# A change to a kernel

A Trainium2 kernel in raw Bass. Each change is traced through the code before it is run; then its result is given, and at the end why.

## The inputs

From the reference program:

~~~python
D_MODEL = 1024
BATCH = 1
SEQ = 1024
DEPTH = 2
DEC_BATCH = 8
DEC_SEQ = 1
PAST_LEN = 4096
PAGE_SIZE = 128
HEAD_DIM = 64
A_WIDTH = D_MODEL // 2
CONV_W = 3
B_HEADS = (D_MODEL // 2) // HEAD_DIM
B_KV_HEADS = 2
SWA_WINDOW = 128
C_WIDTH = D_MODEL // 2
POOL_WINDOWS = (2, 4, 8, 16)
POOL_GROUPS = len(POOL_WINDOWS)
POOL_GC = C_WIDTH // POOL_GROUPS
POOL_PAD = max(POOL_WINDOWS) - 1
D_HEADS = (D_MODEL // 2) // HEAD_DIM
DIL_PATTERNS = ((128, 1), (512, 4), (2048, 16))
DIL_MAX_WINDOW = max(w for w, _ in DIL_PATTERNS)
MEM_LEN = 256
CA_HEADS = 4
CA_HEAD_DIM = D_MODEL // CA_HEADS
FFN_HIDDEN = -(-8 * D_MODEL // (3 * 256)) * 256
N_EVEN = (DEPTH + 1) // 2
N_ODD = DEPTH // 2
EVEN_IN = 3 * A_WIDTH + (B_HEADS + 2 * B_KV_HEADS) * HEAD_DIM
EVEN_SPLITS = (A_WIDTH, 2 * A_WIDTH, 3 * A_WIDTH, 3 * A_WIDTH + B_HEADS * HEAD_DIM,
               3 * A_WIDTH + (B_HEADS + B_KV_HEADS) * HEAD_DIM)
EVEN_MIX = A_WIDTH + B_HEADS * HEAD_DIM
RMS_EPS = 1e-6
~~~

The reference program's inputs, by name, type and shape:

~~~text
x_prompt: float32 [1, 1024, 1024]
x_sample: float32 [8, 1, 1024]
mem_prompt: float32 [1, 256, 1024]
cache_conv: float32 [1, 8, 2, 512]
cache_swa_k: float32 [1, 8, 128, 2, 64]
cache_swa_v: float32 [1, 8, 128, 2, 64]
state_pool: float32 [1, 8, 15, 512]
cache_dil_k: float32 [1, 8, 2048, 8, 64]
cache_dil_v: float32 [1, 8, 2048, 8, 64]
cache_mem_k: float32 [2, 8, 256, 4, 256]
cache_mem_v: float32 [2, 8, 256, 4, 256]
norm_mix: float32 [2, 1024]
norm_ca: float32 [2, 1024]
norm_mem: float32 [2, 1024]
norm_ffn: float32 [2, 1024]
norm_final: float32 [1024]
w_in_even: float32 [1, 1024, 2304]
conv_w: float32 [1, 3, 512]
sinks: float32 [1, 8]
w_out_even: float32 [1, 1024, 1024]
w_in_odd: float32 [1, 1024, 2048]
pool_w: float32 [1, 4, 128, 128]
pool_scale: float32 [1, 512]
w_out_odd: float32 [1, 1024, 1024]
w_ca_q: float32 [2, 1024, 1024]
w_ca_kv: float32 [2, 1024, 2048]
w_ca_o: float32 [2, 1024, 1024]
w_ffn_in: float32 [2, 1024, 5632]
w_ffn_out: float32 [2, 2816, 1024]
~~~

## The kernel

This version passes the check below. Parts that the changes do not touch are left out, as marked.

~~~python
from contextlib import ExitStack
import numpy as np
import concourse.bass as bass
from concourse import mybir
F32 = mybir.dt.float32
F32R = mybir.dt.float32r
ALU = mybir.AluOpType
ACT = mybir.ActivationFunctionType
AX_X = mybir.AxisListType.X
P = 128
D = 1024
SEQ = 1024
BATCH_S = 8
TOK = SEQ + BATCH_S
CH = D // P
TILE = TOK // 3
TILES = [(0, TILE), (TILE, 2 * TILE), (2 * TILE, TOK)]
MEM = 256
# ... lines 19 to 23 left out
PAIRS = 4
CA_HEADS = 4
# ... lines 26 to 31 left out
QB = SEQ // P
GAINS = ["mix0", "mix1", "ca0", "ca1", "mem0", "mem1", "ffn0", "ffn1", "final"]
STASH = 22
JOBS = {"swa": [(qb, (0, 1)) for qb in reversed(range(QB))],
# ... lines 36 to 38 left out
PIECES = [(qb, 4 * part, min(4, qb + 1 - 4 * part), part == 0, 4 * part + 4 > qb)
# ... lines 40 to 71 left out
def tile_plan(name):
    three = lambda who: [(b, who) for b in range(3)]
    if name == "kv0":
        return three("dve") * 2
    if name == "att0":
# ... lines 77 to 84 stand in the diff
    if name.startswith("ffnend"):
        return pair + three("dve") * 8
# ... lines 87 to 95 left out
def job_events(n):
    return {e: n for e in ("scored", "peaked", "biased", "exped", "inverted", "normed", "turned", "turned_in",
                           "mixed", "mixed_out")} | {"drawn": 1, "redrawn": 1}
# ... lines 99 to 101 left out
def phases():
# ... lines 103 to 105 left out
    for l in range(2):
# ... lines 107 to 111 left out
        else:
# ... lines 113 to 115 left out
            for i in range(PAIRS):
                out.append((f"att1_{i}", 1, 3 if i < PAIRS - 1 else 2,
                            {"q_spread": 1, "v_turned": 1, "v_ready": 1, "scored": n + 1, "peaked": n + 1,
                             "biased": len(BIAS_ORDER), "exped": n + 1, "summed_up": QB - 4, "inverted": QB + 1, "normed": 1,
                             "turned": sum(HALVES), "turned_in": sum(HALVES), "mixed": sum(HALVES), "spread": QB, "laid": QB, "scaled": QB, "drawn": 1,
                             "redrawn": 1, "mixed_out": 1}))
# ... lines 122 to 128 stand in the diff
                                                      "combo_lo": len(LO_ORDER)}))
        hidden = {"hid_done": 3, "hid_hi": 4, "hid_lo": 4}
# ... lines 131 to 141 left out
    for i, (name, turns, units, events) in enumerate(out):
# ... lines 143 to 145 left out
            events |= {"tile_done": len(plan), "freed_dve": len(plan)}
# ... lines 147 to 150 left out
PHASES = phases()
# ... lines 152 to 154 left out
def at(event, phase, turn=0, k=0):
    base = CREDIT.get(event, 0)
    for name, turns, _, events in PHASES:
        per = events.get(event, 0)
        if name == phase:
            return turn * per + (base + k)
        base += turns * per
    raise KeyError(phase)
def chunk_ready(source):
    def value(t, k):
        if source.startswith("into_mix0"):
            return at("lo_ready", source, 0, CH * t + k + 1)
        if source.startswith("into"):
            return at("lo_ready", source, 0, 12 * (k // 4) + 4 * t + 4) if k % 4 == 0 else None
        if "out" in source:
            return at("lo_ready", source, 3, 3 + t + 1) if k == 0 else None
        return at("lo_ready", source, 0, 4 * t + k // 2 + 1) if k % 2 == 0 else None
    return value
def bank_wait(phase, turn, p):
    plan = tile_plan(phase)
    bank = plan[p][0]
    before = [j for j in range(p - 1, -1, -1) if plan[j][0] == bank]
    wrap = not before
    j = before[0] if before else max(i for i in range(len(plan)) if plan[i][0] == bank)
    who = plan[j][1]
    done = sum(w == who for _, w in plan[:j + 1])
    total = sum(w == who for _, w in plan)
    return f"freed_{who}", at(f"freed_{who}", phase, turn, done - (total if wrap else 0))
def pairs_ahead(phase, turn=0):
    units = {name: n for name, _, n, _ in PHASES}
    ahead = sum(turns * units for name, turns, units, _ in PHASES[:[p[0] for p in PHASES].index(phase)])
    return turn * (units[phase] // 2) + ahead // 2
def first_slot(phase):
    return sum(turns * units for name, turns, units, _ in PHASES[:[p[0] for p in PHASES].index(phase)]) % 2
# ... lines 189 to 192 left out
def scoring(kind):
    jobs = list(range(len(JOBS[kind])))
    return jobs[:SAMPLE_AT[kind]] + ["sample"] + jobs[SAMPLE_AT[kind]:]
def order_s(kind, job):
    return scoring(kind).index(job)
def groups(kind, emptying=False):
# ... lines 199 to 209 left out
def pipeline(kind, emptying=False):
# ... lines 211 to 222 left out
def heads_view(buf, kind, job, rows=P):
# ... lines 224 to 227 left out
def slot_value(layer, crossing, turn, part=0):
    base, per = (0, 1) if layer == 0 else (8, 1) if crossing else (4, 2)
    return turn * (16 * per) + 16 * (base + part + 1)
def stored_before(layer, crossing, turn, part=0):
    base, per = (1, 1) if layer == 0 else (9, 1) if crossing else (5, 2)
    return turn * (16 * per) + 16 * (base + part)
KV_STORES = 16 * 13
ATT0_LOADS = 16 * 5
DVE_BASE = 1
CONV_STEPS = 6
DVE_PER_TURN = CONV_STEPS
CROSS_STEP = [DVE_BASE + PAIRS * DVE_PER_TURN + 1]
# ... lines 240 to 242 left out
def program(nc, dram):
    ctx = ExitStack()
    with ctx:
# ... lines 246 to 258 left out
        w_hi = place("w_hi", [P, 2, D], F32R)
        w_lo = place("w_lo", [P, 2, D], F32R)
        ident = place("ident", [P, P])
# ... lines 262 to 268 left out
        rs = place("rs", [P, TOK])
# ... lines 270 to 272 left out
        places = {}
        def over(*items, start=None):
            at_, out = start or region, []
            for name, shape, dt in items:
                places[name] = at_
                out.append(place(name, shape, dt, offset=at_))
                at_ += -(-int(np.prod(shape[1:])) * 4 // 32) * 32
            return out
# ... lines 281 to 306 left out
        (_, pool_u, pool_a, pool_b, pool_d, pool_hist, pool_w, pool_rcp, pool_gain, pool_s) = over(
            ("mix1_", [P, CH, TOK], F32), ("pool_u", [P, POOL_PAD + TOK], F32), ("pool_a", [P, POOL_PAD + SEQ], F32),
            ("pool_b", [P, POOL_PAD + SEQ], F32), ("pool_d", [P, 2, TOK], F32),
            ("pool_hist", [P, 4, BATCH_S, POOL_PAD], F32), ("pool_w", [P, 4, P], F32), ("pool_rcp", [P, 4, 16], F32),
            ("pool_gain", [P, 4], F32), ("pool_s", [P, 2, BATCH_S], F32))
        g_hi, g_lo, mem_hi, mem_lo, ptc, qdc = over(
# ... lines 313 to 316 left out
        mem_sum = over(("mem_sum", [P, MEM], F32), start=places["ptc"])[0]
        ones = over(("ones", [P, P], F32), start=places["qdc"])[0]
        mixc, kv_slotc, qc, kc, vnatc, pc_ring, psc, mem_rs = over_h(
# ... lines 320 to 328 stand in the diff
            ("c23", [P, 20, HALF], F32R), ("c2_early", [P, 8, HALF], F32R))
        c0, c1, w_sum, rs_ca = over_h(
# ... lines 331 to 336 left out
        def combination(kind, kp, name):
            part = "hi" if kind in ("hi", "above") else "lo"
# ... lines 339 to 347 left out
        lin3 = ctx.enter_context(nc.psum_tensor("linear", [P, 3 * 512], F32))
        lin = [lin3[:, 512 * i:512 * i + 512] for i in range(3)]
        ps_s = ctx.enter_context(nc.psum_tensor("ps_scores", [P, 1024], F32))
        ps_t = ctx.enter_context(nc.psum_tensor("ps_turned", [P, 1024], F32))
        ps_o = ctx.enter_context(nc.psum_tensor("ps_mixed", [P, 512], F32))
# ... lines 353 to 360 left out
        sem = {n: ctx.enter_context(nc.semaphore(n)) for n in names}
        gate_sem = {n: ctx.enter_context(nc.semaphore(f"passed_{n}")) for n in ("pe", "act", "dve", "pool")}
        dve_step = ctx.enter_context(nc.semaphore("dve_step"))
        landed = [ctx.enter_context(nc.semaphore(f"unit_landed{i}")) for i in range(2)]
        loads = {n: ctx.enter_context(nc.semaphore(f"load_{n}")) for n in
                 ("x00", "x01", "x1", "x2", "consts", "att0", "pool1", "att1", "mem0", "mem1", "k_slot", "v_slot", "mask1")}
        consts_set = ctx.enter_context(nc.semaphore("consts_set"))
        stored = {n: ctx.enter_context(nc.semaphore(f"stored_{n}")) for n in ("k", "v", "u", "y", "past")}
        block = ctx.enter_context(nc.Block())
        def flat(ap):
            return ap if len(ap.shape) == 2 else ap.rearrange("p a n -> p (a n)")
        INTO = {}
# ... lines 373 to 377 left out
        def _(sp):
# ... lines 379 to 386 left out
                    sp.wait_ge(sem["unit_split"], 2 * i + (s + 1))
# ... lines 388 to 405 left out
                        pool.wait_ge(sem["unit_started"], started + s)
# ... lines 407 to 432 left out
                            pool.wait_ge(sem["unit_started"], at("unit_started", ph, i))
# ... lines 434 to 461 left out
                pool.sem_inc(sem["unit_split"], 1)
# ... lines 463 to 465 left out
                pool.sem_inc(sem["unit_split"], 1)
# ... lines 467 to 483 left out
        def _(pe):
            def past_waits():
                pe.sem_inc(gate_sem["pe"], 1)
# ... lines 487 to 490 left out
            def sums_after(phase):
                for t in range(3):
                    sums(t, at("added", phase, 3, 3 + t + 1))
            def enter(phase):
                pe.wait_ge(sem["freed_dve"], at("freed_dve", phase))
# ... lines 496 to 501 left out
                        pe.wait_ge(sem["unit_split"], second_half)
# ... lines 503 to 507 left out
                            mm.then_inc(sem["unit_started"], 1)
                mm.then_inc(sem["tile_done"], 1)
            def unit(phase, turn, u, p, tiles, hi, lo, ready=None, after=None, slot=None, pause=None):
                pe.wait_ge(sem["half_split"], at("half_split", phase, turn, u + 1))
                for t, (a, b) in enumerate(tiles):
                    bank = tile_plan(phase)[p][0]
                    name, value = bank_wait(phase, turn, p)
                    pe.wait_ge(sem[name], value)
                    passes(lin[bank][:, 0:b - a], u % 2 if slot is None else slot,
                           [(slice(P * k, P * k + P), hi[:, k, a:b], lo[:, k, a:b]) for k in range(CH)],
                           unit_first=(t == 0), ready=ready and (lambda k: ready(t, k)),
                           second_half=at("unit_split", phase, turn, u + 1) if t == 0 else None,
                           pause=pause and (lambda: pause(t)))
                    if after:
                        after(t)
                    p += 1
                return p
            def turn_values(phase, turn, k, v, n, new):
                pe.wait_ge(sem[n[0]], n[1])
                pe.wait_ge(sem["mixed_out"], at("mixed_out", *new))
                for b in range(QB):
                    pe.transpose(ps_t[:, P * b:P * b + P], v[:, P * b:P * b + P], ident[:])
                pe.transpose(ps_o[0:BATCH_S, 0:P], v[:, SEQ:TOK], ident[:]).then_inc(sem["v_turned"], 1)
# ... lines 531 to 544 left out
                            pe.wait_ge(sem["q_spread"], at("q_spread", phase, turn, part + 1))
# ... lines 546 to 577 left out
                            pe.wait_ge(sem["v_ready"], at("v_ready", "kv0" if kind == "swa" else phase,
                                                          0 if kind == "swa" else turn, 1 if kind == "swa" else part + 1))
                            pe.wait_ge(sem["mixed_out"], at("mixed_out", phase, turn, jobs_before))
# ... lines 581 to 595 left out
                        pe.wait_ge(sem["drawn"], at("drawn", phase, turn, part + 1))
# ... lines 597 to 599 left out
                        mm.then_inc(sem["redrawn"], 1)
# ... lines 601 to 603 left out
                            pe.wait_ge(sem["drawn"], at("drawn", phase, turn, part + 1))
                        pe.wait_ge(sem["mixed_out"], at("mixed_out", phase, turn, jobs_before + min(t - jobs_before, n - 1)))
# ... lines 606 to 638 left out
            def attention(phase, turn, kind, *args, **kw):
                step = attention_step(phase, turn, kind, *args, **kw)
                for what, job in pipeline(kind):
                    step(what, job)
# ... lines 643 to 648 left out
            def ca_out(l):
# ... lines 650 to 655 left out
                for p in range(6):
                    t, u = p // 2, p % 2
                    a, b = TILES[t]
                    if t == 0:
                        pe.wait_ge(sem["half_split"], at("half_split", ph, 3, u + 1))
                    name, value = bank_wait(ph, 3, p)
                    pe.wait_ge(sem[name], value)
                    passes(lin[tile_plan(ph)[p][0]][:, 0:b - a], u,
# ... lines 664 to 696 stand in the diff
                        pe.wait_ge(sem["block_split"], at("block_split", ph, i, 7 * m + b + 1))
                        for t in range(2):
                            bank = PAIR_BANKS[b][t]
                            if b in OPENING and m == 0:
                                pe.wait_ge(sem["freed_dve"], at("freed_dve", ph, i, {7: -9, 0: -2, 3: -3, 4: -2, 5: -1, 6: 0}[bank]))
                            else:
                                pe.wait_ge(sem["freed_dve"], bank_wait(ph, i, p)[1])
# ... lines 704 to 715 left out
                            mm.then_inc(sem["tile_done"], 1)
# ... lines 717 to 721 left out
                    pe.wait_ge(sem["half_split"], at("half_split", ph, i, u + 1))
# ... lines 723 to 766 left out
                        pe.wait_ge(sem["freed_dve"], at("freed_dve", "att0", i, 3))
# ... lines 768 to 804 left out
                        pe.wait_ge(sem["q_spread"], at("q_spread", ph, 0, 1))
# ... lines 806 to 813 left out
                        pe.wait_ge(sem["freed_dve"], at("freed_dve", ph, 0, 5 if k == 0 else 6))
# ... lines 815 to 823 left out
                        pe.wait_ge(sem["v_ready"], at("v_ready", ph, 0, 1))
# ... lines 825 to 871 left out
                def step(what, k):
                    past_waits()
                    if what == "S":
                        score(k)
                    elif what == "T":
                        turn(k)
                    elif what == "V":
                        mix(k)
                    else:
                        pe.wait_ge(sem["drawn"], at("drawn", ph, 0, 1))
                        for b in range(2):
                            mm = pe.transpose(ps_t[:, P * b:P * b + P], drawn1[:, P * b:P * b + P], ident[:])
                        mm.then_inc(sem["redrawn"], 1)
                return step
            last = None
            for i in range(PAIRS):
# ... lines 888 to 901 left out
                p = unit(ph, 0, 0, 0, TILES, h_hi, h_lo, slot=slot, pause=lambda t: drain(2 * t + 1),
                         after=lambda t: drain(2 * t + 2))
                p = unit(ph, 0, 1, p, TILES, h_hi, h_lo, slot=1 - slot, pause=lambda t: key(2 * t + 1),
                         after=lambda t: key(2 * t + 2))
                if i < PAIRS - 1:
                    unit(ph, 0, 2, p, TILES, h_hi, h_lo, slot=slot, pause=lambda t: fill(2 * t + 1),
                         after=lambda t: fill(2 * t + 2))
# ... lines 909 to 911 left out
                last = step
# ... lines 913 to 920 left out
        def _(act):
            def past_waits():
                act.sem_inc(gate_sem["act"], 1)
            def copy(out, in_, **kw):
                return act.activation(out, in_, ACT.Copy, **kw)
            def roots(name, banks=sum_banks):
                for t, (a, b) in enumerate(TILES):
                    act.wait_ge(sem["summed"], at("summed", name, 0, t + 1))
                    act.activation(rs[:, a:b], banks[t][:, 0:b - a], ACT.Sqrt, bias=eps[:, 0:1], scale=1.0 / D
                                   ).then_inc(sem["rooted"], 1)
            def follow(source, turn, k, n, a, b, sq=None, banks=sq_banks):
                g, hi, _ = INTO[source]
# ... lines 933 to 936 left out
                past_waits()
                act.activation(banks[k % 2][:, 0:b - a] if sq is None else sq, flat(xs), ACT.Square
                               ).then_inc(sem["squared"], 1)
                if hi is not None:
                    copy(flat(hi[:, n, a:b]), flat(xs), scale=gain).then_inc(sem["hi_ready"], 1)
            def follow_turn(phase, i):
                for p in range(6):
                    act.wait_ge(sem["freed_dve"], at("freed_dve", phase, i, p + 1))
                    follow(phase, i, p, bass.ds(2 * i + p // 3, 1), *TILES[p % 3])
            def split(phase, mix, before, hi):
                act.wait_ge(sem["mixed_out"], at("mixed_out", phase))
                act.wait_ge(sem["freed_dve"], at("freed_dve", phase))
                act.wait_ge(sem["tile_done"], at("tile_done", phase))
                for t, (a, b) in enumerate(TILES):
                    for q in range(4):
                        c = slice(2 * q, 2 * q + 2)
                        copy(hi[:, c, a:b], mix[:, c, a:b]).then_inc(sem["hi_ready"], 1)
                act.wait_ge(sem["lo_ready"], at("lo_ready", phase, 0, 12))
            def values_in(vnat, vnew, phase, turn, k):
# ... lines 956 to 962 stand in the diff
                nkb = {"swa": 1, "mem": 2}[kind]
                wide = 512 if kind == "mem" else 256
                for g, group in enumerate(groups(kind, emptying=True)):
# ... lines 966 to 971 stand in the diff
                            act.wait_ge(sem["biased"], at("biased", phase, turn, s + 1))
                            if kind == "mem" and job != "sample" and job >= 2:
# ... lines 974 to 989 left out
                                                    accum_out=den[0:m, c:c + 1])
                            mm.then_inc(sem["exped"], 1)
# ... lines 992 to 999 stand in the diff
                                mm = copy(pt[:, 0:P * nkb], ps_t[:, 0:P * nkb])
                                if kind != "mem":
                                    mm = copy(pt[0:BATCH_S, P * nkb:P * nkb + P], ps_t[0:BATCH_S, P * nkb:P * nkb + P])
# ... lines 1003 to 1005 left out
                        elif what == "R":
                            act.wait_ge(sem["redrawn"], at("redrawn", phase, turn, part + 1))
                            past_waits()
# ... lines 1009 to 1018 left out
                            mm.then_inc(sem["mixed_out"], 1)
                        elif job == "sample":
                            act.wait_ge(sem["mixed"], at("mixed", phase, turn, t + 1))
                            past_waits()
                            copy(drawn[:, 0:wide], ps_o[:, 0:wide]).then_inc(sem["drawn"], 1)
                        else:
                            act.wait_ge(sem["mixed"], at("mixed", phase, turn, t + 1))
                            past_waits()
# ... lines 1027 to 1029 left out
                            else:
                                qb, heads = JOBS[kind][job]
                                r, r_end = HEAD * heads[0], HEAD * (heads[-1] + 1)
                                mm = copy(mix[r:r_end, bass.ds(chunk, 1), P * qb:P * qb + P],
# ... lines 1034 to 1055 stand in the diff
                        copy(combination("hi", kp, name), combination("val", kp, name)).then_inc(sem["combo_hi"], 1)
                def made(n):
                    act.wait_ge(sem["t_made"], at("t_made", f"norm_ffn{l}", 0, n))
                def square(i, p):
                    act.wait_ge(sem["freed_dve"], at("freed_dve", f"caout{l}", i, p + 1))
# ... lines 1061 to 1093 left out
                            act.wait_ge(sem["freed_dve"], at("freed_dve", ph, i, p + 6))
# ... lines 1095 to 1100 left out
                        act.wait_ge(sem["freed_dve"], at("freed_dve", ph, i, 6))
# ... lines 1102 to 1111 left out
                            act.wait_ge(sem["unit_started"], at("unit_started", ph, i, plain))
# ... lines 1113 to 1144 left out
                act.wait_ge(sem["tile_done"], at("tile_done", ph, 0, 14))
# ... lines 1146 to 1149 left out
                            act.wait_ge(sem["freed_dve"], at("freed_dve", ph, 0, 14 + k + 1))
# ... lines 1151 to 1171 left out
            act.wait_ge(sem["freed_dve"], at("freed_dve", "kv0", 0, 6))
# ... lines 1173 to 1175 left out
            with act.Fori(0, PAIRS) as i:
                def store_conv():
                    act.wait_ge(sem["freed_dve"], at("freed_dve", "att0", i, 9))
                    act.dma_start(dram["conv_out"][bass.ds(i, 1)].rearrange("a p n -> p (a n)"), conv_u[:, SEQ:2 + TOK]
                                  ).then_inc(stored["u"], 16)
                attention("att0", i, "swa", mix0, i + 4, p0, pt0, ps0, drawn0, store=store_conv)
            def out_and_memory(l, mix):
                ph = f"norm_ca{l}"
                act.wait_ge(sem["mixed_out"], at("mixed_out", f"split{l}"))
                act.wait_ge(sem["freed_dve"], at("freed_dve", f"split{l}"))
                act.dma_start(mem_raw[:], dram["mem"]).then_inc(loads[f"mem{l}"], 16)
                split(f"split{l}", mix, f"att{l}", h_hi)
                act.wait_ge(loads[f"mem{l}"], 16)
# ... lines 1189 to 1192 left out
                for i in range(4):
                    follow_turn(f"out{l}", i)
                    if i < 2:
                        act.wait_ge(sem["mem_added"], at("mem_added", ph, 0, i))
                        mem_squares(i)
                        for c in range(4 * i, 4 * i + 4):
# ... lines 1199 to 1207 stand in the diff
            act.wait_ge(sem["added"], at("added", "into_mix1", 0, 24))
            for dst, name in ((pool_hist, "pool_hist"), (pool_w, "pool_w"), (pool_rcp, "pool_rcp"), (pool_gain, "pool_gain")):
                act.dma_start(dst[:], dram[name]).then_inc(loads["pool1"], 16)
            act.wait_ge(loads["pool1"], 64)
# ... lines 1212 to 1216 left out
            for g in range(4):
                act.wait_ge(sem["freed_dve"], at("freed_dve", "pool1", 0, 3 * g + 3))
                act.dma_start(dram["pool_out"][g], pool_u[:, SEQ:POOL_PAD + TOK]).then_inc(stored["u"], 16)
# ... lines 1220 to 1222 left out
            act.wait_ge(stored["u"], 16 * (PAIRS + 5))
            act.wait_ge(sem["pooled_out"], at("pooled_out", "pool1", 0, 12))
            act.dma_start(mask1[:], dram["mask1"]).then_inc(loads["att1"], 16)
            act.dma_start(smask1[:], dram["smask1"]).then_inc(loads["att1"], 16)
            def load_slot(i, name, event):
                act.dma_start(kv_slot1[:, :], dram[name][i]).then_inc(loads[event], 16)
            def dilated(i):
                ph = f"att1_{i}"
                def exponential(k):
# ... lines 1232 to 1237 left out
                    qb, kb, nb, opens, _ = PIECES[k]
# ... lines 1239 to 1246 left out
                def step(what, k):
# ... lines 1248 to 1252 left out
                            act.wait_ge(sem["freed_dve"], at("freed_dve", ph, 0, 9))
                            act.dma_start(dram["dil_v_out"][i + 1], v1[:, :]).then_inc(stored["v"], 16)
                    elif what == "T":
                        done = halves_until(k)
# ... lines 1257 to 1272 left out
                        copy(drawn1[:, 0:256], ps_o[:, 0:256]).then_inc(sem["drawn"], 1)
# ... lines 1274 to 1276 left out
                        act.wait_ge(sem["redrawn"], at("redrawn", ph, 0, 1))
# ... lines 1278 to 1281 left out
                        mm.then_inc(sem["mixed_out"], 1)
                return step
            load_slot(0, "dil_k", "k_slot")
            act.wait_ge(sem["freed_dve"], at("freed_dve", "att1pre", 0, 3))
# ... lines 1286 to 1294 left out
                act.wait_ge(sem["freed_dve"], at("freed_dve", ph, 0, 6))
# ... lines 1296 to 1317 left out
        def _(dve):
            steps = [0]
            def past_waits():
                dve.sem_inc(gate_sem["dve"], 1)
# ... lines 1322 to 1329 left out
                dve.wait_ge(sem["squared"], at("squared", source, turn, k + 1))
# ... lines 1331 to 1339 left out
            def inverse_tile(name, t):
                a, b = TILES[t]
                dve.wait_ge(sem["rooted"], at("rooted", name, 0, t + 1))
                dve.reciprocal(rs[:, a:b], rs[:, a:b]).then_inc(sem["rsqrted"], 1)
                dve.wait_ge(sem["rsqrted"], at("rsqrted", name, 0, t + 1))
            def inverse(name):
                for t in range(3):
                    inverse_tile(name, t)
# ... lines 1348 to 1354 left out
            def empty(phase, turn, p, out, factor, w=TILE):
                dve.wait_ge(sem["tile_done"], at("tile_done", phase, turn, p + 1))
                dve.tensor_tensor(out, lin[tile_plan(phase)[p][0]][:, 0:w], factor, ALU.mult).then_inc(sem["freed_dve"], 1)
# ... lines 1358 to 1368 left out
            def attention_ops(phase, turn, kind, p, ps, mask, smask, part=0):
# ... lines 1370 to 1403 left out
                def normalise(job):
                    s, o = before + order_s(kind, job), order_s(kind, job) % 2
                    m = P
                    heads = (0,) if job == "sample" else JOBS[kind][job][1]
                    c = slice(2 * o, 2 * o + len(heads))
                    dve.wait_ge(sem["exped"], at("exped", phase, turn, s + 1))
                    total = den
                    if kind == "swa":
                        dve.tensor_tensor(peak[0:m, c], den[0:m, c], sink_exp[0:m, c], ALU.add).then_inc(sem["sunk"], 1)
                        dve.wait_ge(sem["sunk"], at("sunk", phase, turn, s + 1))
                        total = peak
                    dve.reciprocal(inv[0:m, c], total[0:m, c]).then_inc(sem["inverted"], 1)
                    dve.wait_ge(sem["inverted"], at("inverted", phase, turn, s + 1))
                    if job == "sample" and kind != "mem":
                        w = ps.shape[1]
                        dve.tensor_scalar(sel[kind][:], token_mask[:], ps[:, w - 1:w], inv[0:m, c], ALU.mult, ALU.mult)
                        op = dve.tensor_scalar(ps[:, 0:w - 1], ps[:, 0:w - 1], inv[0:m, c], None, ALU.mult)
                    else:
                        for u in range(len(heads)):
                            dst = place_of(job, u)
                            op = dve.tensor_scalar(dst, dst, inv[0:m, 2 * o + u:2 * o + u + 1], None, ALU.mult)
                    op.then_inc(sem["normed"], 1)
                return bias_of, normalise
            def attention(phase, turn, kind, p, ps, mask, smask, part=0):
                bias_of, normalise = attention_ops(phase, turn, kind, p, ps, mask, smask, part)
                jobs = scoring(kind)
                bias_of(jobs[0])
                for last, job in zip(jobs, jobs[1:]):
                    bias_of(job)
                    normalise(last)
                normalise(jobs[-1])
            def spread(q, qd, ph, turn, part, at_freed):
                dve.wait_ge(sem["freed_dve"], at_freed)
                past_waits()
                cols = qd[:, :, :].rearrange("p b n -> p (b n)")
# ... lines 1439 to 1465 stand in the diff
                zero(f"norm_ffn{l}")
                combine(l)
# ... lines 1468 to 1741 left out
            with dve.Fori(0, PAIRS) as i:
                def step(k):
                    dve.wait_ge(dve_step, i * DVE_PER_TURN + (DVE_BASE + k))
# ... lines 1745 to 1755 left out
                for position in range(2 * FILL_TILES + 1):
# ... lines 1757 to 1787 left out
                    if position == 13:
                        dve.scalar_tensor_tensor(conv_t[:, 0:SEQ], conv_u[:, 1:SEQ + 1], cur[:, 1:2], conv_t[:, 0:SEQ],
                                                 ALU.mult, ALU.add)
                        dve.scalar_tensor_tensor(conv_t[:, SEQ:TOK], past(1), cur[:, 1:2], conv_t[:, SEQ:TOK], ALU.mult, ALU.add
                                                 ).then_inc(dve_step, 1)
                        step(4)
            def out_and_memory(l, mix):
                ph = f"norm_ca{l}"
                dve.wait_ge(sem["mixed_out"], at("mixed_out", f"split{l}"))
# ... lines 1797 to 1799 left out
                for i in range(4):
                    linear_turn(f"out{l}", i)
                    if i < 2:
# ... lines 1803 to 1805 left out
                        dve.wait_ge(sem["mem_hi"], at("mem_hi", ph, 0, i + 1))
                        for c in range(4 * i, 4 * i + 4):
                            op = dve.scalar_tensor_tensor(mem_lo[:, c, :], mem_raw[:, c, :], gains[:, g, c:c + 1],
                                                          mem_hi[:, c, :].bitcast(F32), ALU.mult, ALU.subtract)
                        op.then_inc(sem["mem_lo"], 1)
# ... lines 1811 to 1817 stand in the diff
            out_and_memory(0, mix0)
            cross(0)
            ffn(0)
            dve.wait_ge(loads["pool1"], 64)
            steps[0] = POOL_STEP
            def chained(op):
                steps[0] += 1
                op.then_inc(dve_step, 1)
                dve.wait_ge(dve_step, steps[0])
            chained(dve.memset(pool_u[:, 0:POOL_PAD], 0.0))
            for g, w in enumerate(POOL_WINDOWS):
                if g:
                    dve.wait_ge(sem["delta_ready"], at("delta_ready", "pool1", 0, g))
                    dve.wait_ge(stored["u"], 16 * (PAIRS + g + 1))
# ... lines 1832 to 1914 left out
                def step(what, k):
                    if what == "S":
                        peaks(k)
                    elif what == "T" and k != "sample" and PIECES[k][4]:
                        invert(k)
                    elif what == "V" and k != "sample" and PIECES[k][4]:
                        scale(k)
                    if (what, k) == ("S", 9):
                        invert("sample")
                return step
            last = None
            for i in range(PAIRS):
# ... lines 1927 to 1955 left out
                last = step
# ... lines 1957 to 1969 left out
def unit_list(i):
    def into(w, cols):
        return np.ascontiguousarray(w[:, cols].reshape(CH, P, P).transpose(1, 0, 2).reshape(P, D))
    def block(w, n):
        return into(w, slice(P * n, P * n + P))
# ... lines 1975 to 1977 left out
    units = []
    pair_cols = [np.r_[HEAD * c:HEAD * c + HEAD, HEAD * (4 + c):HEAD * (4 + c) + HEAD] for c in range(PAIRS)]
    for l in range(2):
# ... lines 1981 to 1988 left out
        else:
# ... lines 1990 to 1992 left out
            for c in range(PAIRS):
                units += [block(w[:, 512:], c), block(w[:, 1024:], c)]
                if c < PAIRS - 1:
                    units.append(block(w[:, 1536:], c + 1))
# ... lines 1997 to 2005 stand in the diff
        for s in range(FFN_STEPS):
            units += [paired(wi[:, FFN:], 2 * s), paired(wi[:, FFN:], 2 * s + 1)]
# ... lines 2008 to 2066 left out
OUTS = {"y": (P, CH, TOK), "conv_past": (BATCH_S, 512), "pool_past": (BATCH_S, 14, 512), "swa_k_out": (P, P + BATCH_S),
# ... lines 2068 to 2093 left out
~~~

## The check

Each version is built for the chip and then run in the instruction-level simulator with its race detector on. The run must end, and the outputs must be finite and agree with the reference within bounds. A version can fail by a data race, a semaphore race, a deadlock, NaN or inf, wrong values, a read of memory that it has not written, or a refusal by the build. The simulator fills memory that was never written with NaN and refuses most reads of bytes that still belong to an earlier tile.

## Change 1, to the kernel above

~~~diff
--- before.py
+++ after.py
@@ -77,8 +77,10 @@
         return [(b, "dve") for b in (0, 1)] * 6
     if name.startswith("out") or name.startswith("caout"):
         return three("dve") * 2
+    if name.startswith("crosspre"):
+        return [(2, "dve")]
     if name.startswith("cross"):
-        return [(b, "dve") for b in (0, 1, 2, 0, 1, 2, 0, 1, 2, 0)]
+        return [(b, "dve") for b in (0, 1, 2, 0, 1, 2, 0, 1, 2, 2)][:9 if name.endswith("_3") else 10]
     pair = [(b, "dve") for banks in PAIR_BANKS for b in banks]
     if name.startswith("ffnpre"):
         return pair
@@ -122,7 +124,10 @@
         out.append((f"split{l}", 1, 0, {"hi_ready": 12, "lo_ready": 12}))
         out.append((f"out{l}", 4, 2, tiles(6)))
         out.append((f"norm_ca{l}", 1, 0, PER_NORM | MEM_NORM))
-        out.append((f"cross{l}", CA_HEADS, 6, job_events(len(JOBS["mem"]) + 1) | {"q_spread": 1, "v_turned": 1, "v_ready": 1}))
+        out.append((f"crosspre{l}", 1, 1, {}))
+        for h in range(CA_HEADS):
+            out.append((f"cross{l}_{h}", 1, 6 if h < CA_HEADS - 1 else 5,
+                        job_events(len(JOBS["mem"]) + 1) | {"q_spread": 1, "v_turned": 1, "v_ready": 1}))
         out.append((f"casplit{l}", 1, 0, {"hi_ready": 12, "lo_ready": 12}))
         out.append((f"caout{l}", 4, 2, {"squared": 6, "added": 6}))
         out.append((f"norm_ffn{l}", 1, 0, PER_NORM | {"root_scaled": 3, "rs_kept": 1, "t_made": MADE, "combo_hi": len(LO_ORDER),
@@ -320,9 +325,10 @@
             ("mixc", [P, CH, TOK], F32), ("kv_slotc", [P, BATCH_S * 512], F32), ("qc", [P, 2, TOK], F32),
             ("kc", [P, 2, MEM], F32), ("vnatc", [P, 2, MEM], F32), ("pc_ring", [P, 2, 256], F32), ("psc", [P, 256], F32),
             ("mem_rs", [P, MEM], F32))
-        vc = over(("vc", [P, 2, MEM], F32), start=places["pc_ring"])[0]
         p_c = [pc_ring[:, 0, :], pc_ring[:, 1, :]]
-        drawnc = over(("drawnc", [P, 512], F32), start=places["qc"])[0]
+        drawn_last = over(("drawn_last", [P, 512], F32), start=places["qc"])[0]
+        drawnc = [mixc[:, 2 * h + 2, 0:512] for h in range(CA_HEADS - 1)] + [drawn_last[:, :]]
+        vc = [mixc[:, 2 * h + 1, 512:1024].rearrange("p (c n) -> p c n", c=2) for h in range(CA_HEADS)]
         answer = over(("answer", [P, CH, TOK], F32))[0]
         hid_hi, hid_lo, gate, c23, c2_early = over(
             ("hid_hi", [P, 2, TOK], F32R), ("hid_lo", [P, 2, TOK], F32R), ("gate", [P, 2, TOK], F32),
@@ -664,33 +670,73 @@
                            [(slice(P * k, P * k + P), g_hi[:, k, a:b], g_lo[:, k, a:b]) for k in range(CH)],
                            unit_first=(t == 2 * u), second_half=at("unit_split", ph, 3, u + 1) if t == 0 else None)
             def cross(l):
-                ph = f"cross{l}"
-                sums_after(f"out{l}")
+                ph = f"crosspre{l}"
+                enter(ph)
+                pe.wait_ge(sem["mem_lo"], at("mem_lo", f"norm_ca{l}", 0, 2))
+                unit(ph, 0, 0, 0, [(0, MEM)], mem_hi, mem_lo, slot=first_slot(ph))
                 pe.wait_ge(sem["mem_added"], at("mem_added", f"norm_ca{l}", 0, 3))
                 pe.matmul(ps_o[:, 0:MEM], ones[:], mem_sum[:], start=True, stop=True).then_inc(sem["mem_summed"], 1)
-                enter(ph)
-                pe.wait_ge(sem["mem_lo"], at("mem_lo", f"norm_ca{l}", 0, 2))
-                with pe.Fori(0, CA_HEADS) as i:
-                    p = unit(ph, i, 0, 0, [(0, MEM)], mem_hi, mem_lo)
-                    p = unit(ph, i, 1, p, TILES, g_hi, g_lo, chunk_ready(f"out{l}"))
-                    for u in (2, 3):
-                        p = unit(ph, i, u, p, [(0, MEM)], mem_hi, mem_lo)
-                    p = unit(ph, i, 4, p, TILES, g_hi, g_lo)
-                    p = unit(ph, i, 5, p, [(0, MEM)], mem_hi, mem_lo)
-                    def turn_mem_values():
-                        pe.wait_ge(sem["freed_dve"], at("freed_dve", ph, i, 10))
-                        pe.wait_ge(sem["mixed_out"], at("mixed_out", ph, i))
-                        for c in range(2):
-                            for m in range(2):
-                                mm = pe.transpose(ps_t[:, MEM * m + P * c:MEM * m + P * c + P], vc[:, c, P * m:P * m + P],
-                                                  ident[:])
-                        mm.then_inc(sem["v_turned"], 1)
-                    pe.wait_ge(sem["freed_dve"], at("freed_dve", ph, i, 9))
-                    attention(ph, i, "mem", qc, kc, vnatc, None, qdc, p_c, ptc, psc,
-                              kv_slotc[:, :].rearrange("p (b c n) -> p b c n", b=BATCH_S, c=2),
-                              kv_slotc[:, :].rearrange("p (b m d) -> p b m d", b=BATCH_S, m=2), drawnc,
-                              [("freed_dve", at("freed_dve", ph, i, 10))], turn_v=turn_mem_values,
-                              slots=slot_value(l, 1, i))
+                sums_after(f"out{l}")
+                last = None
+                for h in range(CA_HEADS):
+                    ph = f"cross{l}_{h}"
+                    slot = first_slot(ph)
+                    def redraw(t):
+                        if t == 0 and last:
+                            last("R", "sample")
+                    p = unit(ph, 0, 0, 0, TILES, g_hi, g_lo, chunk_ready(f"out{l}") if h == 0 else None, slot=slot, after=redraw)
+                    p = unit(ph, 0, 1, p, [(0, MEM)], mem_hi, mem_lo, slot=1 - slot)
+                    p = unit(ph, 0, 2, p, TILES, g_hi, g_lo, slot=slot)
+                    p = unit(ph, 0, 3, p, [(0, MEM)], mem_hi, mem_lo, slot=1 - slot)
+                    step = attention_step(ph, 0, "mem", qc, kc, vnatc, None, qdc, p_c, ptc, psc,
+                                          kv_slotc[:, :].rearrange("p (b c n) -> p b c n", b=BATCH_S, c=2),
+                                          kv_slotc[:, :].rearrange("p (b m d) -> p b m d", b=BATCH_S, m=2), drawnc[h], [],
+                                          slots=slot_value(l, 1, h))
+                    pe.wait_ge(sem["freed_dve"], at("freed_dve", ph, 0, 7))
+                    for job in ("sample", 0, 1):
+                        step("S", job)
+                    p = unit(ph, 0, 4, p, [(0, MEM)], mem_hi, mem_lo, slot=slot)
+                    step("S", 2)
+                    pe.wait_ge(sem["freed_dve"], at("freed_dve", ph, 0, 9))
+                    pe.wait_ge(sem["mixed_out"], at("mixed_out", ph))
+                    for c in range(2):
+                        for m in range(2):
+                            mm = pe.transpose(ps_t[:, MEM * m + P * c:MEM * m + P * c + P], vc[h][:, c, P * m:P * m + P], ident[:])
+                    mm.then_inc(sem["v_turned"], 1)
+                    step("T", 0)
+                    for job in range(3, len(JOBS["mem"])):
+                        step("S", job)
+                        step("V", job - 3)
+                        step("T", job - 2)
+                    def next_key(part):
+                        if h == CA_HEADS - 1:
+                            return
+                        if part == 0:
+                            pe.wait_ge(sem["half_split"], at("half_split", ph, 0, 6))
+                            pe.wait_ge(sem["freed_dve"], bank_wait(ph, 0, 9)[1])
+                        if part == 2:
+                            pe.wait_ge(sem["unit_split"], at("unit_split", ph, 0, 6))
+                        for k in (2 * part, 2 * part + 1):
+                            for j, (w, a) in enumerate(((w_hi, mem_hi), (w_hi, mem_lo), (w_lo, mem_hi))):
+                                mm = pe.matmul(lin[2][:, 0:MEM], w[:, 1 - slot, P * k:P * k + P], a[:, k, 0:MEM],
+                                               start=(k == 0 and j == 0), stop=(k == CH - 1 and j == 2))
+                                if k == 0 and j == 0:
+                                    mm.then_inc(sem["unit_started"], 1)
+                        if part == 3:
+                            mm.then_inc(sem["tile_done"], 1)
+                    next_key(0)
+                    step("V", 5)
+                    step("T", 6)
+                    next_key(1)
+                    step("V", 6)
+                    step("T", "sample")
+                    next_key(2)
+                    step("V", "sample")
+                    step("T", 7)
+                    next_key(3)
+                    step("V", 7)
+                    last = step
+                last("R", "sample")
             def ffn(l):
                 def pair(ph, i, m, p, ready=None, after=None):
                     for b, name in enumerate(PRODUCTS):
@@ -956,7 +1002,7 @@
                 act.wait_ge(sem["v_turned"], at("v_turned", phase, turn, k + 1))
                 copy(vnat[:, :, :], ps_t[:, 0:1024].rearrange("p (b d) -> p b d", b=QB))
                 copy(vnew[:, :], ps_o[0:BATCH_S, 0:P]).then_inc(sem["v_ready"], 1)
-            def attention(phase, turn, kind, mix, chunk, p, pt, ps, drawn, part=0, values=None, turned_v=None, store=None):
+            def attention(phase, turn, kind, mix, chunk, p, pt, ps, drawn, part=0, values=None, store=None, ahead={}, redrawn=True):
                 n = len(JOBS[kind])
                 before = part * (n + 1)
                 scale = 1.0 / 16.0 if kind == "mem" else 1.0 / 8.0
@@ -966,6 +1012,10 @@
                     if store and g == len(JOBS[kind]):
                         store()
                     for what, job in group:
+                        if what == "R" and not redrawn:
+                            continue
+                        if (what, job) in ahead:
+                            ahead[what, job]()
                         s, t = before + order_s(kind, job), before + order_t(job, n)
                         o = order_s(kind, job) % 2
                         if what == "S":
@@ -992,8 +1042,6 @@
                             if job == "sample" and values is not None:
                                 slot, src_v = values
                                 act.dma_start(slot, src_v).then_inc(loads["v_slot"], 16)
-                            if job == "sample" and turned_v:
-                                turned_v()
                         elif what == "T":
                             act.wait_ge(sem["turned"], at("turned", phase, turn, t + 1))
                             if job == "sample":
@@ -1034,22 +1082,33 @@
                                           ps_o[r:r_end, 0:P].rearrange("p (a n) -> p a n", a=1))
                             mm.then_inc(sem["mixed_out"], 1)
             def cross(l):
-                ph = f"cross{l}"
-                with act.Fori(0, CA_HEADS) as i:
-                    act.wait_ge(sem["tile_done"], at("tile_done", ph, i, 1))
-                    act.dma_start(kv_slotc[:, :], dram["mem_cache_k"][l, bass.ds(i, 1)].rearrange("a p n -> p (a n)")
-                                  ).then_inc(loads["k_slot"], 16)
-                    act.wait_ge(sem["freed_dve"], at("freed_dve", ph, i, 5))
-                    act.dma_start(dram["mem_k"][l, bass.ds(i, 1)].rearrange("a p c n -> p (a c) n"), kc[:]).then_inc(stored["k"], 16)
-                    act.wait_ge(sem["freed_dve"], at("freed_dve", ph, i, 10))
-                    act.dma_start(dram["mem_v"][l, bass.ds(i, 1)].rearrange("a p c n -> p (a c) n"), vc[:]).then_inc(stored["v"], 16)
+                def redraw(h):
+                    act.wait_ge(sem["redrawn"], at("redrawn", f"cross{l}_{h}", 0, 1))
+                    past_waits()
+                    for half in range(2):
+                        a, o = SEQ + 4 * half, 260 * half
+                        mm = copy(mixc[:, 2 * h:2 * h + 2, a:a + 4],
+                                  ps_t[:, o:o + 256].rearrange("p (c n) -> p c n", c=2)[:, :, 0:128:33])
+                    mm.then_inc(sem["mixed_out"], 1)
+                for h in range(CA_HEADS):
+                    ph = f"cross{l}_{h}"
+                    act.wait_ge(sem["tile_done"], at("tile_done", ph, 0, 1))
+                    act.dma_start(kv_slotc[:, :], dram["mem_cache_k"][l, h]).then_inc(loads["k_slot"], 16)
+                    if h:
+                        redraw(h - 1)
+                    act.wait_ge(sem["freed_dve"], at("freed_dve", ph, 0, 4))
+                    act.dma_start(dram["mem_k"][l, h].rearrange("p c n -> p (c n)"), kc[:, :, :].rearrange("p c n -> p (c n)")).then_inc(stored["k"], 16)
                     def values_turned():
-                        act.wait_ge(sem["v_turned"], at("v_turned", ph, i, 1))
+                        act.wait_ge(sem["freed_dve"], at("freed_dve", ph, 0, 9))
+                        act.dma_start(dram["mem_v"][l, h].rearrange("p c n -> p (c n)"), mixc[:, 2 * h + 1, 512:1024]
+                                      ).then_inc(stored["v"], 16)
+                        act.wait_ge(sem["v_turned"], at("v_turned", ph, 0, 1))
                         copy(vnatc[:, :, :], ps_t[:, 0:512].rearrange("p (m d) -> p m d", m=2)).then_inc(sem["v_ready"], 1)
-                        act.wait_ge(stored["v"], stored_before(l, 1, i + 1))
-                    attention(ph, i, "mem", mixc, 2 * i, p_c, ptc, psc, drawnc,
-                              values=(kv_slotc[:, :], dram["mem_cache_v"][l, bass.ds(i, 1)].rearrange("a p n -> p (a n)")),
-                              turned_v=values_turned)
+                    def values_stored():
+                        act.wait_ge(stored["v"], stored_before(l, 1, h + 1))
+                    attention(ph, 0, "mem", mixc, 2 * h, p_c, ptc, psc, drawnc[h], values=(kv_slotc[:, :], dram["mem_cache_v"][l, h]),
+                              ahead={("T", 0): values_turned, ("V", 4): values_stored}, redrawn=False)
+                redraw(CA_HEADS - 1)
                 split(f"casplit{l}", mixc, ph, g_hi)
                 def high(kp, *names):
                     for name in names:
@@ -1199,9 +1258,9 @@
                             mm = copy(mem_hi[:, c, :], mem_raw[:, c, :], scale=gains[:, g, c:c + 1])
                         mm.then_inc(sem["mem_hi"], 1)
                 act.wait_ge(sem["mem_added"], at("mem_added", ph, 0, 3))
-                roots(ph)
                 act.wait_ge(sem["mem_summed"], at("mem_summed", ph, 0, 1))
                 act.activation(mem_rs[:], ps_o[:, 0:MEM], ACT.Sqrt, bias=eps[:, 0:1], scale=1.0 / D).then_inc(sem["mem_rooted"], 1)
+                roots(ph)
             out_and_memory(0, mix0)
             cross(0)
             ffn(0)
@@ -1439,27 +1498,39 @@
                 dve.tensor_copy(cols[0:HEAD, 0:2 * P:34], q[0:HEAD, SEQ:TOK])
                 dve.tensor_copy(cols[HEAD:P, 1:2 * P:34], q[HEAD:P, SEQ:TOK]).then_inc(sem["q_spread"], 1)
             def cross(l):
-                ph = f"cross{l}"
-                dve.wait_ge(sem["tile_done"], at("tile_done", ph, 0, 1))
-                dve.memset(qdc[:], 0.0).then_inc(dve_step, 1)
-                dve.wait_ge(dve_step, CROSS_STEP[l])
-                with dve.Fori(0, CA_HEADS) as i:
-                    dve.wait_ge(stored["k"], stored_before(l, 1, i))
-                    empty(ph, i, 0, kc[:, 0, :], mem_rs[:], MEM)
+                dve.wait_ge(stored["k"], stored_before(l, 1, 0))
+                empty(f"crosspre{l}", 0, 0, kc[:, 0, :], mem_rs[:], MEM)
+                for h in range(CA_HEADS):
+                    ph = f"cross{l}_{h}"
                     for t, (a, b) in enumerate(TILES):
-                        empty(ph, i, 1 + t, qc[:, 0, a:b], rs[:, a:b])
-                    empty(ph, i, 4, kc[:, 1, :], mem_rs[:], MEM)
-                    dve.wait_ge(stored["v"], stored_before(l, 1, i))
-                    empty(ph, i, 5, vc[:, 0, :], mem_rs[:], MEM)
+                        if h == 0:
+                            inverse_tile(f"norm_ca{l}", t)
+                        empty(ph, 0, t, qc[:, 0, a:b], rs[:, a:b])
+                        if h == 0 and t == 0:
+                            dve.memset(qdc[:], 0.0).then_inc(dve_step, 1)
+                    empty(ph, 0, 3, kc[:, 1, :], mem_rs[:], MEM)
                     for t, (a, b) in enumerate(TILES):
-                        empty(ph, i, 6 + t, qc[:, 1, a:b], rs[:, a:b])
-                    dve.wait_ge(sem["freed_dve"], at("freed_dve", ph, i, 9))
+                        empty(ph, 0, 4 + t, qc[:, 1, a:b], rs[:, a:b])
+                    if h == 0:
+                        dve.wait_ge(dve_step, CROSS_STEP[l])
+                    dve.wait_ge(sem["freed_dve"], at("freed_dve", ph, 0, 7))
                     past_waits()
                     for c in range(2):
                         op = dve.tensor_copy(qdc[:, c, :, :].rearrange("p b n -> p (b n)")[:, 0:64:9], qc[:, c, SEQ:TOK])
                     op.then_inc(sem["q_spread"], 1)
-                    empty(ph, i, 9, vc[:, 1, :], mem_rs[:], MEM)
-                    attention(ph, i, "mem", p_c, psc, None, None)
+                    empty(ph, 0, 7, vc[h][:, 0, :], mem_rs[:], MEM)
+                    bias_of, normalise = attention_ops(ph, 0, "mem", p_c, psc, None, None)
+                    jobs = scoring("mem")
+                    bias_of(jobs[0])
+                    for done, job in zip(jobs, jobs[1:]):
+                        if job == 2:
+                            empty(ph, 0, 8, vc[h][:, 1, :], mem_rs[:], MEM)
+                        bias_of(job)
+                        normalise(done)
+                    normalise(jobs[-1])
+                    if h < CA_HEADS - 1:
+                        dve.wait_ge(stored["k"], stored_before(l, 1, h + 1))
+                        empty(ph, 0, 9, kc[:, 0, :], mem_rs[:], MEM)
                 split(f"casplit{l}", mixc, g_hi, g_lo)
                 dve.tensor_copy(rs_ca[:], rs[:]).then_inc(sem["rs_kept"], 1)
                 dve.wait_ge(sem["rs_kept"], at("rs_kept", f"norm_ffn{l}", 0, 1))
@@ -1811,7 +1882,6 @@
                     if i == 1:
                         dve.wait_ge(sem["mem_added"], at("mem_added", ph, 0, 2))
                         dve.tensor_tensor(mem_sum[:], mem_sum[:], mem_half[:], ALU.add).then_inc(sem["mem_added"], 1)
-                inverse(ph)
                 dve.wait_ge(sem["mem_rooted"], at("mem_rooted", ph, 0, 1))
                 dve.reciprocal(mem_rs[:], mem_rs[:]).then_inc(sem["mem_rsqrted"], 1)
                 dve.wait_ge(sem["mem_rsqrted"], at("mem_rsqrted", ph, 0, 1))
@@ -1997,9 +2067,10 @@
             wo = i["w_out_odd"][0]
         units += [block(wo, n) for n in range(CH)]
         wkv, wq = i["w_ca_kv"][l], i["w_ca_q"][l]
+        wk, wv = wkv[:, :D], wkv[:, D:]
+        units.append(block(wk, 0))
         for h in range(CA_HEADS):
-            wk, wv = wkv[:, :D], wkv[:, D:]
-            units += [block(w, 2 * h + c) for w, c in ((wk, 0), (wq, 0), (wk, 1), (wv, 0), (wq, 1), (wv, 1))]
+            units += [block(w, 2 * h + c) for w, c in ((wq, 0), (wk, 1), (wq, 1), (wv, 0), (wv, 1), (wk, 2))[:5 if h == CA_HEADS - 1 else 6]]
         units += [block(i["w_ca_o"][l], n) for n in range(CH)]
         wi, wo = i["w_ffn_in"][l], i["w_ffn_out"][l]
         units += [paired(wi, 0), paired(wi, 1)]
~~~

### Trace

1. Hunks in order.
- `tile_plan`: `crosspre` uses bank 2. `cross` ends `..., 1, 2, 2`, ten tiles, or nine for `_3`.
- `phases`: `crosspre{l}` (1 unit) and four one-turn phases of 6, 6, 6 and 5 units.
- Buffers: `vc[h]` is `mixc[:, 2h+1, 512:1024]`. `drawnc[h]` is `mixc[:, 2h+2, 0:512]`, or `drawn_last` over `qc` for the last head.
- PE `cross`: unrolled; a key unit first, memory sum before `sums_after`, `next_key` in four parts, `R` inside the next head.
- ACT `attention`: `ahead` hooks, `redrawn=False`; `turned_v` removed.
- ACT `cross`: own `redraw`, stores from `kc` and `mixc`.
- ACT `roots(ph)` moves behind the `mem_rs` root.
- DVE `cross`: inverse per tile, moved `memset(qdc)`, early next key. `inverse(ph)` is removed.
- `unit_list`: `(wk,0)` first, then q0, k1, q1, v0, v1, next k0.

2. Does the weight order match? Units per layer are 1+6+6+6+5 = 24, the old 4*6. PE runs q0 (TILES), k1 (MEM), q1 (TILES), v0, v1, then `next_key`. `(wk, 2)` in head h gives block 2h+2, which is chunk 0 of head h+1. The counts and the order agree.

3. Slots. With `first_slot("crosspre")` = s, head 0 starts on 1-s. Units 0, 2, 4 use `slot` and 1, 3, 5 use `1 - slot`. Six units keep the parity; after 24 units `caout` starts on s, as before. `next_key` waits `half_split` 6 before k=0 and `unit_split` 6 at part 2, which is k=4. It increments `unit_started` once and `tile_done` once.

4. Do wrapped bank waits still cover the right tile when plans differ in length? Head 0, p=0, bank 0: last own use is j=6, so the wait is 7-10 = -3. The last four earlier tiles are out bank 0, out bank 1, out bank 2, crosspre bank 2; count base-3 covers out bank 0. For p=1, j=7 gives -2, covering out bank 1. For p=2, j=9 gives 0, covering crosspre.
Head 1 follows a ten-tile plan, with the same values. Head 3 has nine: p=0 gives 7-9 = -2, through tile 7 of head 2, while bank 0 was tile 6. p=1 gives -1 and p=2 gives 0, both sufficient. `caout` gives -2, -1, 0 against head 3 tiles 6, 7, 8, which are banks 0, 1, 2. Inside a head, p=9 waits freed 9, which is v1 in bank 2.

5. DVE frees tiles in the order 0..2, 3, 4..6, 7, 8, 9, equal to the PE order. `S` starts after freed 7, so `qc` and `kc` are whole. The value transposes wait freed 9.

6. Start of the phase. PE: `enter`, `mem_lo`, key unit, sum into `ps_o`, then `sums_after`. ACT: `mem_summed`, root, then `roots`. DVE: `mem_rooted`, reciprocal, `empty(crosspre)`, then `inverse_tile` 0. No cycle appears. Could a token sum use `ps_o`? The bank list is left out. In the passing order `sums(2)` was followed by the memory matmul with no wait for `rooted`, so sharing `ps_o` would already have raced with the ACT read. The new order depends on the same disjointness. `ps_s` is rewritten only after freed 7, which follows all three `inverse_tile` waits on `rooted`.

7. `ones` lies over `qdc`. Does `memset(qdc)` destroy it before sums 1 and 2? It follows `empty(ph, 0, 0, ...)`, whose `tile_done` comes after all three sums on PE. The Trainium skill (TensorE page) says MATMULs start and complete in program order, so those reads are over. The spread waits `CROSS_STEP[l]` after one `dve_step` increment, the same count as before.

8. `vc[h]` in `mixc`. DVE writes chunk 2h+1, columns 512..1023, at tiles 7 and 8. PE reads them in the value transposes; ACT stores them after freed 9. V jobs of the same head overwrite these columns from job 4 if the jobs ascend by 128 tokens (the `JOBS["mem"]` line is left out). Before `("V", 4)` ACT waits `stored["v"]` at `stored_before(l, 1, h + 1)`: layer 0, head 0 gives 16+16 = 32, one earlier store plus this one. `v_turned` was waited before, so PE's reads are finished. Full increments are used, as the Trainium skill's DMA page requires.

9. `drawnc[h]` in chunk 2h+2, columns 0..511. ACT writes it at V sample of head h, PE reads it in `R` within the next head's unit 0. The next head's V 0 writes the same columns, but ACT first runs `redraw(h - 1)`, which waits `redrawn`. Head 2 uses chunk 6, in range. Head 3 uses `qc`; V sample comes after every S on PE, and ACT waits `mixed`, so the `qc` readers are done.

10. Deferred redraw. ACT waits tile 1 of the next head, loads K, then waits `redrawn`; PE issues `R` right after tile 1. No cycle. `mixed_out` per head is 8 jobs plus redraw = 9, matching `job_events(9)`. PE's value transposes wait `mixed_out` at `ph`, so ACT has finished reading `ps_t`. The column picks 0, 33, 66, 99 plus 128 and 260 end at 487, inside bank 0. The K load overwrites `kv_slotc` after a `tile_done` later than V sample on PE.

11. `kc`. The store waits freed 4, which covers chunks 0 and 1. Early `empty(ph, 0, 9, kc[:, 0, :])` waits `tile_done` 10, later than all S on PE, and `stored["k"]` for head h+1. Chunk 1 of the next head comes after the same waits.

12. Can the interleave lock up? DVE reaches tile 8 after `normalise(0)`, needing exped of job 0. PE issues unit 4 after S 1, and its only wait on DVE is freed 6. S 2, then freed 9, then transposes, then T 0. ACT takes V's copy in `values_turned` just before T 0. Is ACT blocked earlier? An exponential for job 2 has a guard `job >= 2` on reuse of `p_c`. If ACT took S 2 before T 0 while PE's T 0 waits `v_ready`, a cycle would close. The `groups(kind, emptying=True)` order and the guard's value are left out. The printed lines do not show that order, so no cycle is established; the argument name suggests copies out of PSUM come first.

13. Late part: T 6 and V 6, T sample, V sample, T 7, V 7. `next_key` parts touch only bank 2 of `lin`, so attention matmuls do not disturb its open group; `first_mm` clears only its own bank by the Trainium skill's PSUM page. DVE does not read bank 2 until `tile_done` at part 3.

14. Layer 1 and the tail. `stored_before(1, 1, h+1)` is 16*(9+h+1), per one store a head, as before. `casplit` waits `mixed_out` including `redraw(3)`, and `tile_done`, before `g_hi` is overwritten. DVE no longer waits stored v, but ACT does at each head and `vc[h]` is distinct per head.

15. Weighing. The counts, banks, slots and buffer lives all close. The riskiest new access is the V copy-out over `vc[h]` in `mixc`, closed by `act.wait_ge(stored["v"], stored_before(l, 1, h + 1))` ahead of V 4. What remains is the unseen ACT group order of step 12, a possible deadlock that no printed line establishes. The forecast is a pass.

Verdict before the run: it passes the check (chance of passing: 77 in 100).

### Result

The version failed with a data race.

~~~text
PsumBankConflict: PSUM bank conflict (core 0): PE WRITE(ps_mixed) and the earlier Activation WRITE(ps_mixed) both use PSUM bank 7, partitions 0-31, and nothing orders them: the earlier instruction is Activation instruction #358 and engine PE is only synchronized with Activation instructions through #357.
Prior Instruction I-12072 : ACT Activation out=[dt.float32@ps_mixed_set:[[512, 128], [1, 344]]] in=[dt.float32@x_49_set+7912:[[8256, 128], [1, 344]], 0, 1, 0] func=ActivationFunctionType.Square  update:S[squared]++1
Current Instruction I-1864 :  PE Matmult wait:S[mem_added]>=3 out=[dt.float32@ps_mixed_set:[[512, 128], [1, 256]]] in=[dt.float32@mem_sum_126_set:[[256, 128], [1, 256]], dt.float32@ones_127_set:[[128, 128], [1, 128]]] start_tensor_calc=True stop_tensor_calc=True tile_size=(128, 128) tile_position=(0, 0)  update:S[mem_summed]++1
~~~

## Trying a fix

PE Matmult I-1864, the memory sum into `ps_o[:, 0:MEM]`, waits only for `mem_added` 3. The earlier ACT write is the 344-column `ACT.Square` I-12072 into the same PSUM bank 7. It is Activation #358, while PE is ordered only through #357. The square is likely the last one in `follow_turn` of the last `out` turn, with `ps_mixed` among the left-out `sq_banks`. Before the change, `sums_after` waited for `added` at turn 3, counts 4 to 6, which ordered those squares and their DVE reads first. The change moved `sums_after` behind the memory sum. The repair must supply that order. Moving the call ahead of the memory sum also keeps DVE's early `kc` write behind all token-sum reads, which a bare wait would not.

~~~diff
--- before.py
+++ after.py
@@ -675,7 +675,7 @@
                 pe.wait_ge(sem["mem_lo"], at("mem_lo", f"norm_ca{l}", 0, 2))
                 unit(ph, 0, 0, 0, [(0, MEM)], mem_hi, mem_lo, slot=first_slot(ph))
+                sums_after(f"out{l}")
                 pe.wait_ge(sem["mem_added"], at("mem_added", f"norm_ca{l}", 0, 3))
                 pe.matmul(ps_o[:, 0:MEM], ones[:], mem_sum[:], start=True, stop=True).then_inc(sem["mem_summed"], 1)
-                sums_after(f"out{l}")
                 last = None
                 for h in range(CA_HEADS):
~~~

The waits for `added` up to count 6 now precede the `ps_o` matmul in both layers, as in the passing kernel. The first key unit still runs ahead of the sums, and ACT still takes the memory root first. No semaphore count changes, and no cycle appears, because the token sums need neither memory root nor key. The remaining risk is a fault hidden behind this one: the unseen ACT group order of step 12 or a buffer overlap in `mixc`. Chance of passing: 66 in 100.

The patched version passed the check.

The run confirms that token sums issued ahead of the memory sum remove the race. It does not test the claim about "DVE's early `kc` write": no printed line shows token sums under `kc`. The definition of `sq_banks` is left out, but the message places the square: it writes `ps_mixed`, and its offset 7912 is 7 * 1032 + 688, the third tile of chunk 7, which `follow_turn` takes last in turn 3. The body of `sums` is left out too; that it waits for the `added` value handed to it is read from the call. The patched version was not run on a chip. It is a cure; it gives up only the memory sum's place before the token sums. The key unit still stands ahead of the token sums, and ACT still takes the memory root ahead of the token roots.

## Why change 1 failed

The deciding rule is that two engines may not touch one PSUM bank and quadrant at the same time; the Trainium skill's PSUM page says that they collide on the chip. Before the change, `sums_after` protected the memory sum, likely through DVE's wait for `squared`. The key matmuls issued in between make an overlap less likely but order nothing. Besides a collision, squares not yet added could be overwritten.

The trace in hindsight. Step 6 went wrong. It asked only "Could a token sum use `ps_o`?", and then stated "The new order depends on the same disjointness." The old order also protected the squares, which no step visited, although `act.activation(banks[k % 2][:, 0:b - a] ...)` is printed.

The definition of `sq_banks` is left out, but a count makes it likely. PSUM has 8 banks. `lin` takes three, all in use by the `out` tiles. `ps_s`, `ps_t` and `ps_o` are the other 2 + 2 + 1 = 5. `sum_banks` needs three and `sq_banks` two. Step 6 had itself argued that the sums stay out of `ps_o`, which leaves it to the squares, unless banks are shared. It remained to ask which of the printed waits ahead of the moved matmul orders the last turn's sixth square.

Step 15 carried the gap on: "The counts, banks, slots and buffer lives all close" was false for the squares in `ps_o`, and so was its claim that only the group order remained open. The group order left open in step 12 did no harm: the patched version keeps that interleave and passes.

To carry over. When an instruction is moved ahead of a block of waits on the same engine, list everything those waits ordered, reads and writes of its PSUM bank by other engines included, and where the bank list is not shown, count the 8 banks to see who may hold it.
